# A change to a kernel

A Trainium2 kernel in raw Bass for eight cores. Each change is traced through the code before it is run; then its result is given, and at the end why.

## The inputs

From the reference program:

~~~python
D_MODEL = 1024
BATCH = 8
SEQ = 2048
DEPTH = 2
DEC_BATCH = 128
DEC_SEQ = 1
PAST_LEN = 8192
N_A_LAYERS = DEPTH // 2
N_B_LAYERS = DEPTH - N_A_LAYERS
CHUNK = 128
A_WIDTH = 2 * D_MODEL
A_GROUPS = 8
A_GROUP_DIM = A_WIDTH // A_GROUPS
HEAD_DIM = 64
N_HEADS = D_MODEL // HEAD_DIM
N_KV_HEADS = 4
GQA_GROUP = N_HEADS // N_KV_HEADS
WINDOW = 128
Q_BLOCK = 128
ROT_DIM = HEAD_DIM // 4
ROPE_THETA = 500000.0
EPS = 1e-5
BUF_LEN = min(WINDOW, PAST_LEN)
def setup_inputs(seed: int = 0) -> dict:
    key = jax.random.key(seed)
    ks = jax.random.split(key, 20)
    f32 = jnp.float32
    nrm = lambda k, shape, scale: jax.random.normal(k, shape, f32) * scale
    return {
        'x_prompt': nrm(ks[0], (BATCH, SEQ, D_MODEL), 1.0),
        'x_sample': nrm(ks[1], (DEC_BATCH, DEC_SEQ, D_MODEL), 1.0),
        'cache_k': nrm(ks[2], (DEC_BATCH, BUF_LEN, N_KV_HEADS, HEAD_DIM), 1.0),
        'cache_v': nrm(ks[3], (DEC_BATCH, BUF_LEN, N_KV_HEADS, HEAD_DIM), 1.0),
        'norm_a': 1.0 + nrm(ks[4], (N_A_LAYERS, D_MODEL), 0.1),
        'w_in_a': nrm(ks[5], (N_A_LAYERS, D_MODEL, 3 * A_WIDTH), D_MODEL ** -0.5),
        'v_norm_a': 1.0 + nrm(ks[6], (N_A_LAYERS, A_WIDTH), 0.1),
        'w_s_a': nrm(ks[7], (N_A_LAYERS, A_GROUPS, CHUNK, CHUNK), CHUNK ** -0.5),
        'b_s_a': 1.0 + nrm(ks[8], (N_A_LAYERS, A_GROUPS, CHUNK), 0.1),
        'w_out_a': nrm(ks[9], (N_A_LAYERS, A_WIDTH, D_MODEL), A_WIDTH ** -0.5),
        'kv_norm': 1.0 + nrm(ks[10], (D_MODEL,), 0.1),
        'w_kv': nrm(ks[11], (D_MODEL, 2 * N_KV_HEADS * HEAD_DIM), D_MODEL ** -0.5),
        'norm_b': 1.0 + nrm(ks[12], (N_B_LAYERS, D_MODEL), 0.1),
        'w_in_b': nrm(ks[13], (N_B_LAYERS, D_MODEL, 2 * N_HEADS * HEAD_DIM), D_MODEL ** -0.5),
        'sinks_b': nrm(ks[14], (N_B_LAYERS, N_HEADS), 1.0),
        'w_out_b': nrm(ks[15], (N_B_LAYERS, N_HEADS * HEAD_DIM, D_MODEL), (N_HEADS * HEAD_DIM) ** -0.5),
        'final_norm': 1.0 + nrm(ks[16], (D_MODEL,), 0.1),
    }
~~~

## The kernel

This version passes the check below. Parts that the changes do not touch are left out, as marked.

~~~python
import contextlib
import numpy as np
import concourse.bass as bass
import concourse.mybir as mybir
from concourse.bass_utils import run_bass_kernel_spmd
F32 = mybir.dt.float32
BF16 = mybir.dt.bfloat16
AF = mybir.ActivationFunctionType
ALU = mybir.AluOpType
AX = mybir.AxisListType
NCORES = 8
D = 1024
SEQ = 2048
NT = SEQ // 128
NS = 16
AW = 2048
EPS = 1e-5
NEG = -1.0e30
LN2 = 0.6931471805599453
class Region:
    def __init__(self, lo, hi):
        self.lo = lo
        self.hi = hi
    def take(self, n):
        at = self.lo
        self.lo += -(-n // 32) * 32
        assert self.lo <= self.hi, (self.lo, self.hi)
        return at
    def split(self, n):
        at = self.take(n)
        return Region(at, at + n)
class Count:
    def __init__(self, sem):
        self.sem = sem
        self.n = 0
    def up(self, ins):
        ins.then_inc(self.sem, 1)
        self.n += 1
        return self.n
def n_x(blk, c):
    return c + 1 if blk == 0 else 5 + (blk - 1) * 4 + c + 1
def n_v(blk, cb, c):
    return cb * 5 + c + 1 if blk == 0 else 20 + (blk - 1) * 16 + cb * 4 + c + 1
n_h = n_x
def u_hn(blk, c):
    return 2 * blk + c // 2 + 1 + (1 if blk > 0 and c % 2 == 0 else 0)
def n_cc(blk, cc):
    return blk * 16 + cc + 1
def n_z(blk, cc):
    return cc + 1 if blk == 0 else 17 + (blk - 1) * 16 + cc + 1
def n_o(blk, c, db):
    return 2 * c + db + 1 if blk == 0 else 10 + (blk - 1) * 8 + 2 * c + db + 1
def n_b(t):
    return 1 if t == 0 else 2 if t == NT else t + 2
def n_th(t, j):
    return 2 * (n_b(t) - 1) + j + 1
def y_n(t):
    return t + 1
SAMPLE_AT = {1: "tS", 2: "kS0", 3: "kS1", 4: "kS2", 5: "kS3", 6: "sS", 7: "pT", 8: "pm", 9: "oS", 10: "out0", 11: "out1"}
def build_program():
    nc = bass.Bass("TRN2", target_bir_lowering=False)
    V, S, G, P, SP = nc.vector, nc.scalar, nc.gpsimd, nc.tensor, nc.sync
    def din(name, shape):
        return nc.dram_tensor(name, list(shape), F32, kind="ExternalInput").ap()
    def dout(name, shape):
        return nc.dram_tensor(name, list(shape), F32, kind="ExternalOutput").ap()
# ... lines 67 to 97 left out
    nav = dout("nav", [NS, AW])
    h1s = nc.dram_tensor("h1s", [SEQ + 128, D], F32).ap()
    hns = nc.dram_tensor("hns", [SEQ + 128, D], BF16).ap()
    es = contextlib.ExitStack()
    with es:
        base = -(-nc.sbuf_base // 64) * 64
        top = nc.sbuf_top - 64
        es.enter_context(nc.sbuf_tensor("arena", [128, (nc.sbuf_top - base) // 128 * 32], F32))
        def sem(name):
            return es.enter_context(nc.semaphore(name))
        def sb(name, shape, dt, rg):
            n = 4 if dt == F32 else 2
            for s in shape[1:]:
                n *= s
            return nc.alloc_sbuf_tensor_at("sb_" + name, list(shape), dt, offset=rg.take(n))
        rg = Region(base, top)
        rc = rg.split(1408)
        WA = [None] * 12
# ... lines 116 to 119 left out
        bk = [es.enter_context(nc.psum_tensor(f"ps_bk{i}", [128, 512], F32)) for i in range(8)]
        bkT = [b[:].bitcast(BF16).rearrange("p (k t) -> p k t", k=8) for b in bk]
        identb = sb("identb", [128, 128], BF16, rc)
# ... lines 123 to 130 left out
        ssvs = sb("ssvs", [128, 4], F32, rc)
        sv4 = sb("sv4", [128, 4], F32, rc)
        rsv4 = sb("rsv4", [128, 4], F32, rc)
        ssv1 = sb("ssv1", [128, 1], F32, rc)
        tmv = sb("tmv", [128, 1], F32, rc)
        rsv = sb("rsv", [128, 1], F32, rc)
# ... lines 137 to 139 left out
        mhalf = sb("mhalf", [128, 4], F32, rc)
        hTsm = sb("hTsm", [128, 8, NS], BF16, rc)
        ra = Region(rg.lo, top)
        WO = [sb(f"WO{i}", [128, 16, 512], BF16, ra) for i in range(2)]
        wsTm = sb("wsTm", [128, 8, 128], BF16, ra)
        cmask = sb("cmask", [128, 128], BF16, ra)
        btile = sb("btile", [128, 8, 128], BF16, ra)
        bs0 = sb("bs0", [128, 8], F32, ra)
        w00 = sb("w00", [128, 8], F32, ra)
# ... lines 149 to 155 left out
        wsss = sb("wsss", [128, 8, NS], BF16, ra)
# ... lines 157 to 167 left out
        gvrow = wo1f[:, 0:AW]
        vf32 = wo1f[:, AW:2 * AW]
        WB = [WA[4], WA[5], WA[6], WA[7], WA[0]]
        WOB = [WA[8], WA[1]]
# ... lines 172 to 236 left out
        sSb = pD[:, 0:258].rearrange("p (a k) -> p a k", a=2)
        d_ident, d_ga, d_xss, d_gvrow, d_nav = (sem(n) for n in ("d_ident", "d_ga", "d_xss", "d_gvrow", "d_nav"))
        d_small = sem("d_small")
        d_xs = [sem(f"d_xs{i}") for i in range(2)]
        d_x0 = [sem(f"d_x0{i}") for i in range(4)]
        d_wa = [sem(f"d_wa{i}") for i in range(12)]
        d_wo = [sem(f"d_wo{i}") for i in range(2)]
        d_mix = sem("d_mix")
        d_hs = [sem(f"d_hs{i}") for i in range(2)]
        d_h1 = [sem(f"d_h1_{i}") for i in range(2)]
        d_h1s = sem("d_h1s")
        d_hn = [sem(f"d_hn{i}") for i in range(2)]
        d_hTS = sem("d_hTS")
# ... lines 250 to 257 left out
        pe_x, pe_v, pe_g, pe_u, pe_gs, pe_z, pe_o = (sem("pe_" + n) for n in ("x", "v", "g", "u", "gs", "z", "o"))
        act_sq, act_xn = sem("act_sq"), sem("act_xn")
        act_vsq, act_silu, act_vf = sem("act_vsq"), sem("act_silu"), sem("act_vf")
        pool_xm, pool_xr, pool_rv = sem("pool_xm"), sem("pool_xr"), sem("pool_rv")
        dve_xT, dve_v, dve_sv, dve_svm, dve_wss, dve_cm = (
            sem("dve_" + n) for n in ("xT", "v", "sv", "svm", "wss", "cm"))
        dve_y1, dve_zz, dve_h, dve_smp, dve_yTs, dve_nav = (sem("dve_" + n) for n in ("y1", "zz", "h", "smp", "yTs", "nav"))
# ... lines 265 to 279 left out
        w_in_v = w_in_a.rearrange("(k p) c -> p k c", p=128)
        w_out_v = w_out_a.rearrange("(k p) c -> p k c", p=128)
# ... lines 282 to 284 left out
        def sp_program():
            SP.dma_start(out=x0[0][:], in_=xp[0:128, :]).then_inc(d_x0[0], 16)
            SP.dma_start(out=gaT[:], in_=gaT_d[:, :]).then_inc(d_ga, 16)
            SP.dma_start(out=x0[1][:], in_=xp[128:256, :]).then_inc(d_x0[1], 16)
            SP.dma_start(out=x0[2], in_=xp[256:384, :]).then_inc(d_x0[2], 16)
            SP.dma_start(out=x0[3], in_=xp[384:512, :]).then_inc(d_x0[3], 16)
            SP.dma_start(out=hsA[0][0:NS, :], in_=xsm[:, :]).then_inc(d_xss, 16)
            SP.dma_start(out=gvrow[0:NS, :], in_=gv_row.partition_broadcast(NS)).then_inc(d_gvrow, 16)
            SP.dma_start(out=gvT[:], in_=gvT_d[:, :]).then_inc(d_small, 16)
            SP.dma_start(out=bs0[:], in_=bs0_d.partition_broadcast(128)).then_inc(d_small, 16)
            SP.dma_start(out=w00[:], in_=w00_d.partition_broadcast(128)).then_inc(d_small, 16)
            SP.dma_start(out=gkvT[:], in_=gkvT_d[:, :]).then_inc(d_small, 16)
            SP.dma_start(out=gbT[:], in_=gbT_d[:, :]).then_inc(d_small, 16)
            def store_hn(blk, c):
                r0 = SEQ if c == 4 else (blk * 4 + c) * 128
                n = NS if c == 4 else 128
                SP.wait_ge(act_hn, n_h(blk, c))
                SP.dma_start(out=hns[r0:r0 + n, :], in_=hn[c % 2][0:n, :]).then_inc(d_hn[c % 2], 16)
            for blk in range(4):
                if blk > 0:
                    store_hn(blk - 1, 2)
                    store_hn(blk - 1, 3)
                if blk == 0:
                    SP.wait_ge(dve_nav, 1)
                    SP.dma_start(out=nav[:, :], in_=vf32[0:NS, :]).then_inc(d_nav, 16)
                if blk < 3:
                    for c in range(2):
                        r0 = ((blk + 1) * 4 + c) * 128
                        SP.wait_ge(act_xn, n_x(blk, 2 + c))
                        SP.dma_start(out=xs[c][:], in_=xp[r0:r0 + 128, :]).then_inc(d_xs[c], 16)
                for c in range(2):
                    r0 = (blk * 4 + c) * 128
                    if blk == 0:
                        SP.wait_ge(pe_z, n_z(0, 16))
                        SP.wait_ge(act_xn, n_x(0, 4))
                    else:
                        SP.wait_ge(d_h1[c], nth(2 * blk))
# ... lines 322 to 342 left out
            def load_hT(t):
                if t >= 3:
                    SP.wait_ge(pe_b[4], n_b(t - 3))
                SP.dma_start_transpose(out=hTb[t % 3][:], in_=hns[t * 128:(t + 1) * 128, :]).then_inc(d_hTb[t % 3], 16)
                if t >= 3:
                    SP.wait_ge(pool_rot, n_b(t - 3))
                SP.dma_start(out=rope[t % 3][:], in_=rope_d[t * 128:(t + 1) * 128, :]).then_inc(d_rope[t % 3], 16)
            def load_h1(t):
                if t >= 4:
                    SP.wait_ge(act_yn, y_n(t - 4))
                SP.dma_start(out=hsB[t % 4][:], in_=h1s[t * 128:(t + 1) * 128, :]).then_inc(d_hsB[t % 4], 16)
            def store_y(t):
                SP.wait_ge(pool_out, y_n(t))
                SP.dma_start(out=yp[t * 128:(t + 1) * 128, :], in_=yn[t % 2][:]).then_inc(d_y[t % 2], 16)
# ... lines 357 to 376 left out
            for t in range(NT + 2):
# ... lines 378 to 397 left out
                if t == 14:
                    SP.wait_ge(pool_yS, 1)
                    SP.dma_start(out=ysm[:, :], in_=hsS[0:NS, :]).then_inc(d_ys, 16)
            SP.wait_ge(d_nav, 16)
            SP.wait_ge(d_nkp, 32)
            SP.wait_ge(d_cpy, nth(2 * NS))
# ... lines 404 to 407 left out
        def pe_program():
            def x_T(blk, c):
                n = NS if c == 4 else 128
                P.wait_ge(act_xn, n_x(blk, c))
                if n_x(blk, c) == 1:
                    P.wait_ge(d_ident, 16)
                else:
                    P.wait_ge(dve_xT, n_x(blk, c) - 1)
                src = xsn[c % 2]
                for k in range(8):
                    ins = P.transpose(bkT[6][:, k, 0:n], src[0:n, k * 128:(k + 1) * 128], identb[0:n, 0:n])
                ins.then_inc(pe_x, 1)
            def v_part(blk, cb, c):
# ... lines 421 to 423 left out
                if blk == 0 and c == 0:
                    P.wait_ge(d_wa[4 + cb], 16)
                if blk > 0 and cb == 0:
                    P.wait_ge(dve_h, n_o(blk - 1, 2 + c // 2, c % 2))
                    if blk == 1 and c < 2:
                        P.wait_ge(dve_h, n_o(0, 4, c))
                if i > 4:
                    P.wait_ge(dve_v, i - 4)
                n = NS if c == 4 else 128
                pt = bk[(i - 1) % 4]
                for k in range(8):
                    lhs = xTs[:, k, :] if c == 4 else xT[:, k, c * 128:(c + 1) * 128]
                    ins = P.matmul(pt[0:n, :], lhs, WA[4 + cb][:, k, :], start=(k == 0), stop=(k == 7))
                ins.then_inc(pe_v, 1)
            def gate_up(blk, cc):
                co = (cc % 4) * 128
                wu, wg = WA[cc // 4], WA[8 + cc // 4]
                pg, pu = bk[cc % 2], bk[2 + cc % 2]
                if blk == 0 and cc % 4 == 0:
                    P.wait_ge(d_wa[8 + cc // 4], 16)
                if cc < 2:
                    P.wait_ge(dve_v, n_v(blk, 3, 4 if blk == 0 else 3))
                else:
                    P.wait_ge(act_silu, n_cc(blk, cc - 2) + (1 if blk else 0))
                for k in range(8):
                    ins = P.matmul(pg[:], wg[:, k, co:co + 128], xT[:, k, :], start=(k == 0), stop=(k == 7))
                ins.then_inc(pe_g, 1)
                if blk == 0 and cc % 4 == 0:
                    P.wait_ge(d_wa[cc // 4], 16)
                if cc >= 2:
                    P.wait_ge(dve_y1, n_cc(blk, cc - 2))
                for k in range(8):
                    ins = P.matmul(pu[:], wu[:, k, co:co + 128], xT[:, k, :], start=(k == 0), stop=(k == 7))
                ins.then_inc(pe_u, 1)
                if blk == 0:
                    for o, w in ((0, wg), (16 * NS, wu)):
# ... lines 460 to 463 left out
            def mix(blk, cc):
                pz = bk[4 + cc % 2]
                if cc == 0:
                    P.wait_ge(dve_wss, blk + 1)
                if cc >= 2:
                    P.wait_ge(dve_zz, n_cc(blk, cc - 2))
                for c in range(4):
                    ins = P.matmul(pz[:, c * 128:(c + 1) * 128], vraw[c][:, cc * 128:(cc + 1) * 128], wss[c][:, cc // 2, :],
                                   start=True, stop=True)
                ins.then_inc(pe_z, 1)
            def out_part(blk, c, db):
                i = n_o(blk, c, db)
                n = NS if c == 4 else 128
                pt = bk[(2 * c + db) % 4]
                if c < 2:
                    if 2 * c + db < 2:
                        P.wait_ge(act_silu, n_cc(blk, 15) + (1 if blk else 0))
                    else:
                        P.wait_ge(dve_y1, n_cc(blk, 15))
                else:
                    P.wait_ge(dve_h, i - 4)
                if blk == 0 and c == 0:
                    P.wait_ge(d_wo[db], 16)
                if c == 4 and db == 0:
                    P.wait_ge(dve_yTs, 1)
                for cc in range(16):
                    if c == 0 and db == 0:
                        P.wait_ge(pool_y, n_cc(blk, cc))
                    lhs = yTs[:, cc, :] if c == 4 else yT[:, cc, c * 128:(c + 1) * 128]
                    ins = P.matmul(pt[0:n, :], lhs, WO[db][:, cc, :], start=(cc == 0), stop=(cc == 15))
                ins.then_inc(pe_o, 1)
            for blk in range(4):
# ... lines 496 to 513 left out
                if blk == 0:
                    P.wait_ge(dve_smp, 2)
                    P.wait_ge(dve_zz, n_cc(0, 14))
                    for cc in range(16):
                        ins = P.matmul(bk[4][:, cc * NS:(cc + 1) * NS], vraws[0:NS, cc * 128:(cc + 1) * 128],
                                       wsss[0:NS, cc // 2, :], start=True, stop=True)
                    ins.then_inc(pe_z, 1)
                for c in range(4):
                    out_part(blk, c, 0)
                    if blk < 3 and c != 1:
                        x_T(blk + 1, c)
                    out_part(blk, c, 1)
                    if blk < 3 and c == 0:
                        x_T(blk + 1, 1)
# ... lines 528 to 578 left out
            def k_T(t):
                P.wait_ge(pool_rot, n_b(t))
                P.wait_ge(act_kx, n_b(t))
                P.wait_ge(act_b2, n_b(t))
                for p in range(2):
                    ins = P.transpose(bkT[7][:, p, :], qk[t % 2][:, 16 + 2 * p:18 + 2 * p, :].rearrange("p h d -> p (h d)"), identb[:])
                ins.then_inc(pe_kT, 1)
            def q_T(t):
                P.wait_ge(pool_rot, n_b(t))
                P.wait_ge(act_b2, n_b(t))
                P.wait_ge(act_b1, n_b(t))
                P.wait_ge(dve_sg, n_th(NT if t == 0 else t, 0))
                for m in range(8):
                    ins = P.transpose(bkT[4][:, m, :], qk[t % 2][:, 2 * m:2 * m + 2, :].rearrange("p h d -> p (h d)"), identb[:])
                ins.then_inc(pe_qT, 1)
# ... lines 594 to 609 left out
            def p_T(s):
                P.wait_ge(act_e, s + 1)
                if s == 0:
                    P.wait_ge(dve_h, n_o(3, 3, 1))
                elif (s - 1) % 4 == 3:
                    P.wait_ge(act_PT, s // 4)
                else:
                    P.wait_ge(dve_PT, (s - 1) // 4 * 3 + (s - 1) % 4 + 1)
                for h in range(4):
                    for b in range(2):
                        ins = P.transpose(bkT[2][:, 2 * h + b, :], Pb[s % 2][:, h, b * 128:(b + 1) * 128], identb[:])
                ins.then_inc(pe_PT, 1)
# ... lines 622 to 637 left out
            def og_T(t):
                P.wait_ge(pool_og, 2 * t + 2)
                if t + 2 < NT:
                    P.wait_ge(act_b1, n_b(t + 2))
                if t > 0:
                    P.wait_ge(dve_add, 2 * (t - 1) + 1)
                for m in range(8):
                    ins = P.transpose(bkT[6][:, m, :], og[t % 2][:, m * 128:(m + 1) * 128], identb[:])
                ins.then_inc(pe_ogT, 1)
            def out(t, db):
                P.wait_ge(act_ogT, t + 1)
                if t == 0:
                    P.wait_ge(d_wa[8 if db == 0 else 1], 32)
                if db == 1:
                    if t + 2 < NT:
                        P.wait_ge(dve_qT, t + 3)
                    else:
                        P.wait_ge(dve_add, 2 * (t - 1) + 2)
                for m in range(8):
                    ins = P.matmul([pC, pA][db][:], ogT[t % 2][:, m, :], WOB[db][:, m, :], start=(m == 0), stop=(m == 7))
                ins.then_inc(pe_out, 1)
# ... lines 659 to 774 left out
            def x_norm(blk, c):
                n = NS if c == 4 else 128
                src = hsA[0] if c == 4 else x0[c] if blk == 0 else xs[c % 2]
                S.wait_ge(pool_xr, n_x(blk, c))
                S.activation(out=xsn[c % 2][0:n, :], in_=src[0:n, :], func=AF.Copy, scale=rsx[0:n, c % 2:c % 2 + 1]).then_inc(act_xn, 1)
# ... lines 780 to 795 left out
            def h_norm(blk, c):
                i = n_h(blk, c)
                n = NS if c == 4 else 128
                S.wait_ge(dve_h, n_o(blk, c, 1))
                if u_hn(blk, c) > 1:
                    S.wait_ge(d_hn[c % 2], nth(u_hn(blk, c) - 1))
                S.activation(out=hn[c % 2][0:n, :], in_=hsA[c % 2][0:n, :], func=AF.Square, accum_out=ssh[0:n, :]).then_inc(act_hsq, 1)
                S.wait_ge(pool_rs, i)
                S.activation(out=hn[c % 2][0:n, :], in_=hsA[c % 2][0:n, :], func=AF.Copy, scale=rsh[0:n, 0:1]).then_inc(act_hn, 1)
# ... lines 805 to 872 left out
            def tanh(t, j):
                n = NS if t == NT else 128
                S.wait_ge(pe_b[3 + j], n_b(t))
                if n_b(t) > 1:
                    S.wait_ge(dve_sg, n_th(t, j) - 2)
                S.activation(out=th[j][0:n, :], in_=pj[3 + j][0:n, :], func=AF.Tanh, scale=0.5).then_inc(act_th, 1)
            def exps(t, g):
                s = 4 * t + g
                S.wait_ge(dve_nm, s + 1)
                if s >= 2:
                    S.wait_ge(pe_PT, s - 1)
                for h in range(4):
                    ins = S.activation(out=Pb[s % 2][:, h, :], in_=Sm[s % 2][:, h, :], func=AF.Exp, scale=-1.0,
                                       bias=nm[t % 2][:, 4 * g + h:4 * g + h + 1])
                ins.then_inc(act_e, 1)
            def sink_e(t, half):
                hs = slice(8 * half, 8 * half + 8)
                S.wait_ge(pool_sm, 2 * t + half + 1)
                if t >= 2:
                    S.wait_ge(dve_den, 2 * (t - 2) + half + 1)
                S.activation(out=esk[t % 2][:, hs], in_=sm[t % 2][:, hs], func=AF.Exp).then_inc(act_es, 1)
            def y_sq(t):
                S.wait_ge(dve_add, 2 * t + 2)
                if t >= 2:
                    S.wait_ge(d_y[t % 2], nth(t // 2))
                S.activation(out=yn[t % 2][:], in_=hsB[t % 4][:], func=AF.Square, accum_out=ssy[:]).then_inc(act_ysq, 1)
            def y_norm(t):
                S.wait_ge(pool_yr, t + 1)
                S.activation(out=yn[t % 2][:], in_=hsB[t % 4][:], func=AF.Copy, scale=rsy[:, 0:1]).then_inc(act_yn, 1)
            def og_T(t):
                S.wait_ge(pe_ogT, t + 1)
                if t >= 2:
                    S.wait_ge(pe_out, 2 * (t - 2) + 2)
                S.activation(out=ogT[t % 2][:], in_=bkT[6], func=AF.Copy).then_inc(act_ogT, 1)
# ... lines 907 to 961 left out
        def dve_program():
            def x_T(blk, c):
                n = NS if c == 4 else 128
                dst = xTs[:] if c == 4 else xT[:, :, c * 128:(c + 1) * 128]
                V.wait_ge(pe_x, n_x(blk, c))
                if blk == 0 and c == 0:
                    V.wait_ge(d_ga, 16)
                V.tensor_tensor(out=dst, in0=bkT[6][:, :, 0:n], in1=gaT[:].unsqueeze(2).broadcast_to([128, 8, n]),
                                op=ALU.mult).then_inc(dve_xT, 1)
            def v_cast(blk, cb, c):
                i = n_v(blk, cb, c)
                cs = slice(cb * 512, (cb + 1) * 512)
                V.wait_ge(act_vsq, i)
                if c == 4:
                    V.tensor_copy(out=vraws[0:NS, cs], in_=bk[(i - 1) % 4][0:NS, :]).then_inc(dve_v, 1)
                else:
                    V.tensor_copy(out=vraw[c][:, cs], in_=bk[(i - 1) % 4][:]).then_inc(dve_v, 1)
            def zz(blk, cc):
                V.wait_ge(pe_z, n_z(blk, cc))
                if n_cc(blk, cc) > 2:
                    V.wait_ge(pool_y, n_cc(blk, cc) - 2)
                if blk > 0 and cc == 0:
                    V.wait_ge(d_hn[1], nth(u_hn(blk - 1, 3)))
                V.scalar_tensor_tensor(
                    out=zzb[cc % 2][:].rearrange("p (c i) -> p c i", c=4),
                    in0=bk[4 + cc % 2][:].rearrange("p (c i) -> p c i", c=4), scalar=gvT[:, cc:cc + 1],
                    in1=btile[:, cc // 2, :].unsqueeze(1).broadcast_to([128, 4, 128]),
                    op0=ALU.mult, op1=ALU.add).then_inc(dve_zz, 1)
            def h_add(blk, c, db):
                n = NS if c == 4 else 128
                hc = slice(db * 512, (db + 1) * 512)
                V.wait_ge(pe_o, n_o(blk, c, db))
                if db == 0:
                    if c == 4:
                        V.wait_ge(d_xss, 32)
                    else:
                        V.wait_ge(d_hs[c % 2], nth(2 * blk + c // 2 + 1))
                hb = hsA[0] if c == 4 else hsA[c % 2]
                V.tensor_tensor(out=hb[0:n, hc], in0=bk[(2 * c + db) % 4][0:n, :], in1=hb[0:n, hc],
                                op=ALU.add).then_inc(dve_h, 1)
            def fold(j):
                V.wait_ge(d_wa[(4, 5, 6, 7, 0)[j]], 32)
                if j == 0:
                    V.wait_ge(d_small, 80)
                for k in range(8):
                    gb, gk = gbT[:, k:k + 1], gkvT[:, k:k + 1]
                    w = WB[j]
                    if j == 0:
                        wq = w[:, k, 0:320].rearrange("p (x c) -> p x c", x=2)[:, :, 0:128]
                        V.tensor_scalar(out=wq, in0=wq, scalar1=gb, scalar2=None, op0=ALU.mult)
                        V.tensor_scalar(out=w[:, k, 128:160], in0=w[:, k, 128:160], scalar1=gk, scalar2=None, op0=ALU.mult)
                        ins = V.tensor_scalar(out=w[:, k, 288:512], in0=w[:, k, 288:512], scalar1=gk, scalar2=None, op0=ALU.mult)
                    elif j <= 2:
                        V.tensor_scalar(out=w[:, k, 0:384], in0=w[:, k, 0:384], scalar1=gb, scalar2=None, op0=ALU.mult)
                        ins = V.tensor_scalar(out=w[:, k, 384:512], in0=w[:, k, 384:512], scalar1=gk, scalar2=None, op0=ALU.mult)
                    else:
                        ins = V.tensor_scalar(out=w[:, k, :], in0=w[:, k, :], scalar1=gb, scalar2=None, op0=ALU.mult)
                ins.then_inc(dve_wg, 1)
            for blk in range(4):
                if blk == 0:
                    for c in range(5):
                        x_T(0, c)
                    for c in range(5):
                        v_cast(0, 0, c)
                    V.wait_ge(d_mix, 48)
                    V.tensor_tensor(out=wsTm[:], in0=wsTm[:], in1=cmask[:].unsqueeze(1).broadcast_to([128, 8, 128]),
                                    op=ALU.mult).then_inc(dve_cm, 1)
                    for cb in range(1, 4):
                        for c in range(5):
                            v_cast(0, cb, c)
                else:
                    for cb in range(4):
                        for c in range(4):
                            v_cast(blk, cb, c)
                V.wait_ge(act_vsq, n_v(blk, 3, 4 if blk == 0 else 3))
                n = blk + 1 + (1 if blk else 0)
                V.reduce_sum(out=sv4[:], in_=ssv[:].rearrange("p (c b) -> p c b", c=4), axis=AX.X).then_inc(dve_sv, 1)
                V.wait_ge(dve_sv, n)
                V.tensor_scalar(out=sv4[:], in0=sv4[:], scalar1=1.0 / AW, scalar2=EPS, op0=ALU.mult,
                                op1=ALU.add).then_inc(dve_svm, 1)
                V.wait_ge(pool_rv, n)
                if blk == 0:
                    V.wait_ge(dve_cm, 1)
                for c in range(4):
                    ins = V.tensor_scalar(out=wss[c][:], in0=wsTm[:], scalar1=rsv4[:, c:c + 1], scalar2=None, op0=ALU.mult)
                ins.then_inc(dve_wss, 1)
                if blk == 0:
                    V.reduce_sum(out=ssv1[0:NS, :], in_=ssvs[0:NS, :], axis=AX.X).then_inc(dve_sv, 1)
                    V.wait_ge(dve_sv, 2)
                    V.tensor_scalar(out=tmv[0:NS, :], in0=ssv1[0:NS, :], scalar1=1.0 / AW, scalar2=EPS, op0=ALU.mult,
                                    op1=ALU.add).then_inc(dve_svm, 1)
                    V.wait_ge(pool_rv, 2)
                    V.wait_ge(d_small, 80)
                    V.wait_ge(d_gvrow, 16)
                    V.tensor_tensor(out=wsss[0:NS], in0=identb[0:NS, 0:NS].unsqueeze(1).broadcast_to([NS, 8, NS]),
                                    in1=w00[0:NS].unsqueeze(2).broadcast_to([NS, 8, NS]), op=ALU.mult).then_inc(dve_smp, 1)
                    V.wait_ge(dve_smp, 1)
                    V.tensor_scalar(out=wsss[0:NS], in0=wsss[0:NS], scalar1=rsv[0:NS, 0:1], scalar2=None,
                                    op0=ALU.mult).then_inc(dve_smp, 1)
                    V.wait_ge(act_vf, 4)
                    V.scalar_tensor_tensor(out=vf32[0:NS, :], in0=vf32[0:NS, :], scalar=rsv[0:NS, 0:1], in1=gvrow[0:NS, :],
                                           op0=ALU.mult, op1=ALU.mult).then_inc(dve_nav, 1)
                for cc in range(16):
                    V.wait_ge(pe_u, n_cc(blk, cc))
                    V.wait_ge(act_silu, n_cc(blk, cc) + (1 if blk else 0))
                    V.tensor_tensor(out=yT[:, cc, :], in0=bk[2 + cc % 2][:], in1=sgb[cc % 2][:], op=ALU.mult).then_inc(dve_y1, 1)
                    if cc > 0:
                        zz(blk, cc - 1)
                    if blk == 3 and cc in (8, 12):
                        fold(cc // 4 - 2)
                zz(blk, 15)
                if blk == 0:
                    w = 16 * NS
                    v3 = lambda ap: ap.rearrange("p (c t) -> p c t", c=16)
                    V.wait_ge(act_silu, 17)
                    V.tensor_tensor(out=sgb[0][:, 0:w], in0=bk[7][:, w:2 * w], in1=sgb[0][:, 0:w], op=ALU.mult).then_inc(dve_smp, 1)
                    V.wait_ge(pe_z, n_z(0, 16))
                    V.wait_ge(pool_y, 15)
                    V.tensor_tensor(out=v3(zzb[0][:, 0:w]), in0=v3(bk[4][:, 0:w]),
                                    in1=gvT[:].unsqueeze(2).broadcast_to([128, 16, NS]), op=ALU.mult).then_inc(dve_smp, 1)
                    V.wait_ge(dve_smp, 4)
                    V.tensor_tensor(out=zzb[0][:, 0:w].rearrange("p (g r) -> p g r", g=8),
                                    in0=zzb[0][:, 0:w].rearrange("p (g r) -> p g r", g=8),
                                    in1=bs0[:].unsqueeze(2).broadcast_to([128, 8, 2 * NS]), op=ALU.add).then_inc(dve_smp, 1)
                    V.wait_ge(dve_smp, 5)
                    V.tensor_tensor(out=yTs[:].rearrange("p c t -> p (c t)"), in0=zzb[0][:, 0:w], in1=sgb[0][:, 0:w],
                                    op=ALU.mult).then_inc(dve_yTs, 1)
                for c in range(4):
                    h_add(blk, c, 0)
                    if blk < 3 and c != 1:
                        x_T(blk + 1, c)
                    h_add(blk, c, 1)
                    if blk < 3 and c == 0:
                        x_T(blk + 1, 1)
# ... lines 1096 to 1100 left out
            def gate(t, j):
                n = NS if t == NT else 128
                dst = sgS if t == NT else sg[t % 2]
                cs = slice(512 * j, 512 * j + 512)
                V.wait_ge(act_th, n_th(t, j))
                if 2 <= t < NT:
                    V.wait_ge(pool_sgr, 2 * (t - 2) + j + 1)
                V.scalar_tensor_tensor(out=dst[0:n, cs], in0=th[j][0:n, :], scalar=1.0, in1=pj[3 + j][0:n, :], op0=ALU.add,
                                       op1=ALU.mult).then_inc(dve_sg, 1)
            def k_T(t):
                V.wait_ge(pe_kT, t + 1)
                if t == 0:
                    V.wait_ge(pool_set, 1)
                if t >= 2:
                    V.wait_ge(pe_S, 4 * (t - 2) + 4)
                V.tensor_copy(out=kTr[:, :, t % 3, :], in_=bkT[7][:, 0:2, :]).then_inc(dve_kT, 1)
            def q_T(t):
                V.wait_ge(pe_qT, t + 1)
                if t >= 2:
                    V.wait_ge(pe_S, 4 * (t - 2) + 4)
                V.tensor_copy(out=qT[t % 2][:], in_=bkT[4]).then_inc(dve_qT, 1)
# ... lines 1122 to 1134 left out
            def p_T(s):
                V.wait_ge(pe_PT, s + 1)
                if s >= 2:
                    V.wait_ge(pe_PV, s - 1)
                V.tensor_copy(out=PTb[s % 2][:], in_=bkT[2]).then_inc(dve_PT, 1)
# ... lines 1140 to 1154 left out
            def add(t, db):
                hc = slice(db * 512, (db + 1) * 512)
                V.wait_ge(pe_out, 2 * t + db + 1)
                if db == 0:
                    V.wait_ge(d_hsB[t % 4], nth(t // 4 + 1))
                V.tensor_tensor(out=hsB[t % 4][:, hc], in0=[pC, pA][db][:], in1=hsB[t % 4][:, hc], op=ALU.add).then_inc(dve_add, 1)
# ... lines 1161 to 1222 left out
            V.tensor_scalar(out=sinkl[:], in0=sink[:], scalar1=LN2, scalar2=None, op0=ALU.add)
            V.tensor_scalar(out=sinkcn[:], in0=sinkc[:], scalar1=-1.0, scalar2=None, op0=ALU.mult).then_inc(dve_set, 1)
            for t in (0, NT):
                gate(t, 0)
# ... lines 1227 to 1254 left out
        def pool_program():
            def load_wa(i):
                G.dma_start(out=WA[i][:], in_=w_in_v[:, :, i * 512:(i + 1) * 512]).then_inc(d_wa[i], 16)
            def x_rs(blk, c):
                i = n_x(blk, c)
                n = NS if c == 4 else 128
                G.wait_ge(act_sq, i)
                col = slice(c % 2, c % 2 + 1)
                G.tensor_scalar(out=tmx[0:n, col], in0=ssx[0:n, col], scalar1=1.0 / D, scalar2=EPS, op0=ALU.mult,
                                op1=ALU.add).then_inc(pool_xm, 1)
                G.wait_ge(pool_xm, i)
                G.tensor_tensor(out=rsx[0:n, col], in0=tmx[0:n, col], in1=mhalf[0:n, 0:1], op=ALU.pow).then_inc(pool_xr, 1)
            def v_rs(blk):
                G.wait_ge(dve_svm, blk + 1 + (1 if blk else 0))
                G.tensor_tensor(out=rsv4[:], in0=sv4[:], in1=mhalf[:], op=ALU.pow).then_inc(pool_rv, 1)
            G.memset(mhalf[:], -0.5).then_inc(pool_c, 1)
            G.dma_start(out=identb[:], in_=ident_d[:, :]).then_inc(d_ident, 16)
            load_wa(4)
            load_wa(5)
            G.wait_ge(pool_c, 1)
            x_rs(0, 0)
            load_wa(6)
            x_rs(0, 1)
            load_wa(7)
            x_rs(0, 2)
            G.dma_start(out=cmask[:], in_=cmask_d[:, :]).then_inc(d_mix, 16)
            G.dma_start(out=wsTm[:].rearrange("p g i -> p (g i)"), in_=wsT_d[:, :]).then_inc(d_mix, 16)
            x_rs(0, 3)
            G.dma_start(out=btile[:].rearrange("p g i -> p (g i)"), in_=bs_d.partition_broadcast(128)).then_inc(d_mix, 16)
            load_wa(0)
            x_rs(0, 4)
            for i in (8, 1, 9, 2, 10, 3, 11):
                load_wa(i)
            G.dma_start(out=WO[0][:], in_=w_out_v[:, :, 0:512]).then_inc(d_wo[0], 16)
            v_rs(0)
            G.wait_ge(dve_svm, 2)
            G.tensor_tensor(out=rsv[0:NS, :], in0=tmv[0:NS, :], in1=mhalf[0:NS, 0:1], op=ALU.pow).then_inc(pool_rv, 1)
            G.wait_ge(d_nav, 16)
            G.dma_start(out=WO[1][:], in_=w_out_v[:, :, 512:1024]).then_inc(d_wo[1], 16)
            def h_rs(blk, c):
                i = n_h(blk, c)
                n = NS if c == 4 else 128
                G.wait_ge(act_hsq, i)
                G.tensor_scalar(out=msh[0:n, :], in0=ssh[0:n, :], scalar1=1.0 / D, scalar2=EPS, op0=ALU.mult,
                                op1=ALU.add).then_inc(pool_ms, 1)
                G.wait_ge(pool_ms, i)
                G.tensor_tensor(out=rsh[0:n, :], in0=msh[0:n, :], in1=mhalf[0:n, 0:1], op=ALU.pow).then_inc(pool_rs, 1)
            def mul_y(blk, cc):
                G.wait_ge(dve_zz, n_cc(blk, cc))
                G.tensor_tensor(out=yT[:, cc, :], in0=zzb[cc % 2][:], in1=yT[:, cc, :], op=ALU.mult).then_inc(pool_y, 1)
            for blk in range(4):
                if blk > 0:
                    v_rs(blk)
                if blk == 3:
                    G.wait_ge(pe_v, n_v(3, 3, 3))
                    for j in range(4):
                        G.dma_start(out=WB[j][:], in_=w_b_v[:, :, j * 512:(j + 1) * 512]).then_inc(d_wa[4 + j], 16)
                for cc in range(16):
                    if cc > 0:
                        mul_y(blk, cc - 1)
                    if blk < 3 and cc in (5, 9):
                        x_rs(blk + 1, cc // 4 - 1)
                    if blk == 3 and cc == 4:
                        G.wait_ge(pe_u, n_cc(3, 3))
                        G.dma_start(out=WB[4][:], in_=w_b_v[:, :, 2048:2560]).then_inc(d_wa[0], 16)
                        G.wait_ge(pe_g, n_cc(3, 3))
                        G.dma_start(out=WOB[0][:], in_=w_outb_v[:, :, 0:512]).then_inc(d_wa[8], 16)
                    if blk == 3 and cc == 8:
                        G.wait_ge(pe_u, n_cc(3, 7))
                        G.dma_start(out=WOB[1][:], in_=w_outb_v[:, :, 512:1024]).then_inc(d_wa[1], 16)
                mul_y(blk, 15)
                for c in range(4):
                    t = blk * 4 + c
                    if blk < 3 and c < 2:
                        x_rs(blk + 1, c + 2)
                    G.wait_ge(dve_h, n_o(blk, c, 1))
                    G.dma_start(out=h1s[t * 128:(t + 1) * 128, :], in_=hsA[c % 2][:]).then_inc(d_h1[c % 2], 16)
                    h_rs(blk, c)
                if blk == 0:
                    G.wait_ge(dve_h, n_o(0, 4, 1))
                    G.dma_start(out=h1s[SEQ:SEQ + NS, :], in_=hsA[0][0:NS, :]).then_inc(d_h1s, 16)
                    h_rs(0, 4)
            G.wait_ge(pe_o, n_o(3, 3, 1))
            G.memset(kTr[:, :, 2, :], 0.0)
            G.memset(va[2][:, :, 0:64], 0.0)
# ... lines 1340 to 1342 left out
            def rotary(t):
# ... lines 1344 to 1354 left out
                G.tensor_tensor(out=rA[0:n].rearrange("p x h d -> p (x h) d"), in0=x[0:n].rearrange("p (h d) -> p h d", d=8),
                                in1=rp[0:n, 0:8].unsqueeze(1).broadcast_to([n, 40, 8]), op=ALU.mult).then_inc(pool_ra, 1)
                for w in range(2):
                    G.tensor_tensor(out=rB[0:n, w], in0=x[0:n, 160 * w:160 * w + 160].rearrange("p (h d) -> p h d", d=8),
# ... lines 1359 to 1367 left out
            def sink_m(t, half):
                hs = slice(8 * half, 8 * half + 8)
                G.wait_ge(dve_nm, 4 * t + 2 * half + 2)
                if t >= 2:
                    G.wait_ge(act_es, 2 * (t - 2) + half + 1)
                G.tensor_tensor(out=sm[t % 2][:, hs], in0=nm[t % 2][:, hs], in1=sinkl[:, hs], op=ALU.add).then_inc(pool_sm, 1)
            def weigh(t, half):
                i = 2 * t + half + 1
# ... lines 1376 to 1391 left out
            def y_rs(t):
                G.wait_ge(act_ysq, t + 1)
                G.tensor_scalar(out=msy[:], in0=ssy[:], scalar1=1.0 / D, scalar2=EPS, op0=ALU.mult, op1=ALU.add).then_inc(pool_ym, 1)
                G.wait_ge(pool_ym, t + 1)
                G.tensor_tensor(out=rsy[:], in0=msy[:], in1=mhalf[:, 0:1], op=ALU.pow).then_inc(pool_yr, 1)
            def y_out(t):
                G.wait_ge(act_yn, t + 1)
                if t == 0:
                    G.wait_ge(d_gf, 16)
                G.tensor_tensor(out=yn[t % 2][:], in0=yn[t % 2][:], in1=gfrow[:], op=ALU.mult).then_inc(pool_out, 1)
# ... lines 1402 to 1456 left out
    cmask = (j <= i).astype(np.float32)
# ... lines 1458 to 1464 left out
def _head_order():
    return np.array([4 * (2 * (c // 4) + half) + c % 4 for c in range(8) for half in range(2)])
_NC_CACHE = {}
def kernel(x_prompt, x_sample, cache_k, cache_v, norm_a, w_in_a, v_norm_a, w_s_a, b_s_a, w_out_a,
# ... lines 1469 to 1480 left out
    shared = dict(
# ... lines 1482 to 1486 left out
        w00=f(np.asarray(w_s_a)[0, :, 0, 0]), bs=f(np.asarray(b_s_a)[0].reshape(-1)),
        bs0=f(np.asarray(b_s_a)[0, :, 0]), sinks=f(np.asarray(sinks_b).reshape(-1)[ho]),
        sinkc=f(np.tile(np.asarray(sinks_b).reshape(-1)[ho].reshape(2, 8).T, (NS, 1))),
# ... lines 1490 to 1506 left out
    R = res.results
# ... lines 1508 to 1513 left out
    nav = np.concatenate([R[c]["nav"] for c in range(NCORES)]).reshape(1, 128, 1, AW).astype(np.float32)
    return (y_prompt, y_sample, nk_p, nv_p, nk_s, nv_s, nav)
~~~

## The check

Each version is built for the chip and then run in the instruction-level simulator with its race detector on. The run must end, and the outputs must be finite and agree with the reference within bounds. A version can fail by a data race, a semaphore race, a deadlock, NaN or inf, wrong values, a read of memory that it has not written, or a refusal by the build. The simulator fills memory that was never written with NaN and refuses most reads of bytes that still belong to an earlier tile.

## Change 1, to the kernel above

~~~diff
--- before.py
+++ after.py
@@ -49,6 +49,8 @@
 def n_z(blk, cc):
     return cc + 1 if blk == 0 else 17 + (blk - 1) * 16 + cc + 1
 def n_o(blk, c, db):
+    if blk == 0 and c < 2:
+        return 2 * db + c + 1
     return 2 * c + db + 1 if blk == 0 else 10 + (blk - 1) * 8 + 2 * c + db + 1
 def n_b(t):
     return 1 if t == 0 else 2 if t == NT else t + 2
@@ -240,6 +242,7 @@
         d_xs = [sem(f"d_xs{i}") for i in range(2)]
         d_x0 = [sem(f"d_x0{i}") for i in range(4)]
         d_wa = [sem(f"d_wa{i}") for i in range(12)]
+        d_wa8b, d_wa0b = sem("d_wa8b"), sem("d_wa0b")
         d_wo = [sem(f"d_wo{i}") for i in range(2)]
         d_mix = sem("d_mix")
         d_hs = [sem(f"d_hs{i}") for i in range(2)]
@@ -289,6 +292,7 @@
             SP.dma_start(out=x0[2], in_=xp[256:384, :]).then_inc(d_x0[2], 16)
             SP.dma_start(out=x0[3], in_=xp[384:512, :]).then_inc(d_x0[3], 16)
             SP.dma_start(out=hsA[0][0:NS, :], in_=xsm[:, :]).then_inc(d_xss, 16)
+            SP.wait_ge(d_wa[4], 16)
             SP.dma_start(out=gvrow[0:NS, :], in_=gv_row.partition_broadcast(NS)).then_inc(d_gvrow, 16)
             SP.dma_start(out=gvT[:], in_=gvT_d[:, :]).then_inc(d_small, 16)
             SP.dma_start(out=bs0[:], in_=bs0_d.partition_broadcast(128)).then_inc(d_small, 16)
@@ -305,13 +309,15 @@
                     store_hn(blk - 1, 2)
                     store_hn(blk - 1, 3)
                 if blk == 0:
-                    SP.wait_ge(dve_nav, 1)
-                    SP.dma_start(out=nav[:, :], in_=vf32[0:NS, :]).then_inc(d_nav, 16)
+                    SP.wait_ge(pe_v, n_v(0, 3, 4))
                 if blk < 3:
                     for c in range(2):
                         r0 = ((blk + 1) * 4 + c) * 128
                         SP.wait_ge(act_xn, n_x(blk, 2 + c))
                         SP.dma_start(out=xs[c][:], in_=xp[r0:r0 + 128, :]).then_inc(d_xs[c], 16)
+                if blk == 0:
+                    SP.wait_ge(dve_nav, 1)
+                    SP.dma_start(out=nav[:, :], in_=vf32[0:NS, :]).then_inc(d_nav, 16)
                 for c in range(2):
                     r0 = (blk * 4 + c) * 128
                     if blk == 0:
@@ -441,6 +447,8 @@
                 pg, pu = bk[cc % 2], bk[2 + cc % 2]
                 if blk == 0 and cc % 4 == 0:
                     P.wait_ge(d_wa[8 + cc // 4], 16)
+                if blk == 0 and cc == 2:
+                    P.wait_ge(d_wa8b, 16)
                 if cc < 2:
                     P.wait_ge(dve_v, n_v(blk, 3, 4 if blk == 0 else 3))
                 else:
@@ -450,6 +458,8 @@
                 ins.then_inc(pe_g, 1)
                 if blk == 0 and cc % 4 == 0:
                     P.wait_ge(d_wa[cc // 4], 16)
+                if blk == 0 and cc == 2:
+                    P.wait_ge(d_wa0b, 16)
                 if cc >= 2:
                     P.wait_ge(dve_y1, n_cc(blk, cc - 2))
                 for k in range(8):
@@ -472,7 +482,6 @@
                                    start=True, stop=True)
                 ins.then_inc(pe_z, 1)
             def out_part(blk, c, db):
-                i = n_o(blk, c, db)
                 n = NS if c == 4 else 128
                 pt = bk[(2 * c + db) % 4]
                 if c < 2:
@@ -481,7 +490,7 @@
                     else:
                         P.wait_ge(dve_y1, n_cc(blk, 15))
                 else:
-                    P.wait_ge(dve_h, i - 4)
+                    P.wait_ge(dve_h, n_o(blk, c - 2, db))
                 if blk == 0 and c == 0:
                     P.wait_ge(d_wo[db], 16)
                 if c == 4 and db == 0:
@@ -518,7 +527,14 @@
                         ins = P.matmul(bk[4][:, cc * NS:(cc + 1) * NS], vraws[0:NS, cc * 128:(cc + 1) * 128],
                                        wsss[0:NS, cc // 2, :], start=True, stop=True)
                     ins.then_inc(pe_z, 1)
-                for c in range(4):
+                if blk == 0:
+                    out_part(0, 0, 0)
+                    x_T(1, 0)
+                    out_part(0, 1, 0)
+                    out_part(0, 0, 1)
+                    x_T(1, 1)
+                    out_part(0, 1, 1)
+                for c in range(2 if blk == 0 else 0, 4):
                     out_part(blk, c, 0)
                     if blk < 3 and c != 1:
                         x_T(blk + 1, c)
@@ -1017,15 +1033,28 @@
                     else:
                         ins = V.tensor_scalar(out=w[:, k, :], in0=w[:, k, :], scalar1=gb, scalar2=None, op0=ALU.mult)
                 ins.then_inc(dve_wg, 1)
+            def sample_v():
+                V.reduce_sum(out=ssv1[0:NS, :], in_=ssvs[0:NS, :], axis=AX.X).then_inc(dve_sv, 1)
+                V.wait_ge(dve_sv, 2)
+                V.tensor_scalar(out=tmv[0:NS, :], in0=ssv1[0:NS, :], scalar1=1.0 / AW, scalar2=EPS, op0=ALU.mult,
+                                op1=ALU.add).then_inc(dve_svm, 1)
+                V.wait_ge(pool_rv, 2)
+                V.wait_ge(d_small, 80)
+                V.wait_ge(d_gvrow, 16)
+                V.tensor_tensor(out=wsss[0:NS], in0=identb[0:NS, 0:NS].unsqueeze(1).broadcast_to([NS, 8, NS]),
+                                in1=w00[0:NS].unsqueeze(2).broadcast_to([NS, 8, NS]), op=ALU.mult).then_inc(dve_smp, 1)
+                V.wait_ge(dve_smp, 1)
+                V.tensor_scalar(out=wsss[0:NS], in0=wsss[0:NS], scalar1=rsv[0:NS, 0:1], scalar2=None,
+                                op0=ALU.mult).then_inc(dve_smp, 1)
+                V.wait_ge(act_vf, 4)
+                V.scalar_tensor_tensor(out=vf32[0:NS, :], in0=vf32[0:NS, :], scalar=rsv[0:NS, 0:1], in1=gvrow[0:NS, :],
+                                       op0=ALU.mult, op1=ALU.mult).then_inc(dve_nav, 1)
             for blk in range(4):
                 if blk == 0:
                     for c in range(5):
                         x_T(0, c)
                     for c in range(5):
                         v_cast(0, 0, c)
-                    V.wait_ge(d_mix, 48)
-                    V.tensor_tensor(out=wsTm[:], in0=wsTm[:], in1=cmask[:].unsqueeze(1).broadcast_to([128, 8, 128]),
-                                    op=ALU.mult).then_inc(dve_cm, 1)
                     for cb in range(1, 4):
                         for c in range(5):
                             v_cast(0, cb, c)
@@ -1039,34 +1068,24 @@
                 V.wait_ge(dve_sv, n)
                 V.tensor_scalar(out=sv4[:], in0=sv4[:], scalar1=1.0 / AW, scalar2=EPS, op0=ALU.mult,
                                 op1=ALU.add).then_inc(dve_svm, 1)
+                if blk == 0:
+                    V.wait_ge(d_small, 80)
+                    V.wait_ge(d_mix, 48)
+                    V.tensor_tensor(out=wsTm[:], in0=wsTm[:], in1=cmask[:].unsqueeze(1).broadcast_to([128, 8, 128]),
+                                    op=ALU.mult).then_inc(dve_cm, 1)
+                    V.wait_ge(dve_cm, 1)
                 V.wait_ge(pool_rv, n)
-                if blk == 0:
-                    V.wait_ge(dve_cm, 1)
                 for c in range(4):
                     ins = V.tensor_scalar(out=wss[c][:], in0=wsTm[:], scalar1=rsv4[:, c:c + 1], scalar2=None, op0=ALU.mult)
                 ins.then_inc(dve_wss, 1)
-                if blk == 0:
-                    V.reduce_sum(out=ssv1[0:NS, :], in_=ssvs[0:NS, :], axis=AX.X).then_inc(dve_sv, 1)
-                    V.wait_ge(dve_sv, 2)
-                    V.tensor_scalar(out=tmv[0:NS, :], in0=ssv1[0:NS, :], scalar1=1.0 / AW, scalar2=EPS, op0=ALU.mult,
-                                    op1=ALU.add).then_inc(dve_svm, 1)
-                    V.wait_ge(pool_rv, 2)
-                    V.wait_ge(d_small, 80)
-                    V.wait_ge(d_gvrow, 16)
-                    V.tensor_tensor(out=wsss[0:NS], in0=identb[0:NS, 0:NS].unsqueeze(1).broadcast_to([NS, 8, NS]),
-                                    in1=w00[0:NS].unsqueeze(2).broadcast_to([NS, 8, NS]), op=ALU.mult).then_inc(dve_smp, 1)
-                    V.wait_ge(dve_smp, 1)
-                    V.tensor_scalar(out=wsss[0:NS], in0=wsss[0:NS], scalar1=rsv[0:NS, 0:1], scalar2=None,
-                                    op0=ALU.mult).then_inc(dve_smp, 1)
-                    V.wait_ge(act_vf, 4)
-                    V.scalar_tensor_tensor(out=vf32[0:NS, :], in0=vf32[0:NS, :], scalar=rsv[0:NS, 0:1], in1=gvrow[0:NS, :],
-                                           op0=ALU.mult, op1=ALU.mult).then_inc(dve_nav, 1)
                 for cc in range(16):
                     V.wait_ge(pe_u, n_cc(blk, cc))
                     V.wait_ge(act_silu, n_cc(blk, cc) + (1 if blk else 0))
                     V.tensor_tensor(out=yT[:, cc, :], in0=bk[2 + cc % 2][:], in1=sgb[cc % 2][:], op=ALU.mult).then_inc(dve_y1, 1)
                     if cc > 0:
                         zz(blk, cc - 1)
+                    if blk == 0 and cc == 1:
+                        sample_v()
                     if blk == 3 and cc in (8, 12):
                         fold(cc // 4 - 2)
                 zz(blk, 15)
@@ -1086,7 +1105,14 @@
                     V.wait_ge(dve_smp, 5)
                     V.tensor_tensor(out=yTs[:].rearrange("p c t -> p (c t)"), in0=zzb[0][:, 0:w], in1=sgb[0][:, 0:w],
                                     op=ALU.mult).then_inc(dve_yTs, 1)
-                for c in range(4):
+                if blk == 0:
+                    h_add(0, 0, 0)
+                    x_T(1, 0)
+                    h_add(0, 1, 0)
+                    h_add(0, 0, 1)
+                    x_T(1, 1)
+                    h_add(0, 1, 1)
+                for c in range(2 if blk == 0 else 0, 4):
                     h_add(blk, c, 0)
                     if blk < 3 and c != 1:
                         x_T(blk + 1, c)
@@ -1277,20 +1303,18 @@
             x_rs(0, 1)
             load_wa(7)
             x_rs(0, 2)
+            G.dma_start(out=WA[8][:, :, 0:256], in_=w_in_v[:, :, 4096:4352]).then_inc(d_wa[8], 16)
+            G.dma_start(out=WA[0][:, :, 0:256], in_=w_in_v[:, :, 0:256]).then_inc(d_wa[0], 16)
+            x_rs(0, 3)
             G.dma_start(out=cmask[:], in_=cmask_d[:, :]).then_inc(d_mix, 16)
             G.dma_start(out=wsTm[:].rearrange("p g i -> p (g i)"), in_=wsT_d[:, :]).then_inc(d_mix, 16)
-            x_rs(0, 3)
             G.dma_start(out=btile[:].rearrange("p g i -> p (g i)"), in_=bs_d.partition_broadcast(128)).then_inc(d_mix, 16)
-            load_wa(0)
             x_rs(0, 4)
-            for i in (8, 1, 9, 2, 10, 3, 11):
+            G.dma_start(out=WA[8][:, :, 256:512], in_=w_in_v[:, :, 4352:4608]).then_inc(d_wa8b, 16)
+            G.dma_start(out=WA[0][:, :, 256:512], in_=w_in_v[:, :, 256:512]).then_inc(d_wa0b, 16)
+            for i in (9, 1, 10, 2, 11, 3):
                 load_wa(i)
             G.dma_start(out=WO[0][:], in_=w_out_v[:, :, 0:512]).then_inc(d_wo[0], 16)
-            v_rs(0)
-            G.wait_ge(dve_svm, 2)
-            G.tensor_tensor(out=rsv[0:NS, :], in0=tmv[0:NS, :], in1=mhalf[0:NS, 0:1], op=ALU.pow).then_inc(pool_rv, 1)
-            G.wait_ge(d_nav, 16)
-            G.dma_start(out=WO[1][:], in_=w_out_v[:, :, 512:1024]).then_inc(d_wo[1], 16)
             def h_rs(blk, c):
                 i = n_h(blk, c)
                 n = NS if c == 4 else 128
@@ -1303,15 +1327,20 @@
                 G.wait_ge(dve_zz, n_cc(blk, cc))
                 G.tensor_tensor(out=yT[:, cc, :], in0=zzb[cc % 2][:], in1=yT[:, cc, :], op=ALU.mult).then_inc(pool_y, 1)
             for blk in range(4):
-                if blk > 0:
-                    v_rs(blk)
+                v_rs(blk)
                 if blk == 3:
                     G.wait_ge(pe_v, n_v(3, 3, 3))
                     for j in range(4):
                         G.dma_start(out=WB[j][:], in_=w_b_v[:, :, j * 512:(j + 1) * 512]).then_inc(d_wa[4 + j], 16)
                 for cc in range(16):
+                    if blk == 0 and cc == 2:
+                        G.wait_ge(dve_svm, 2)
+                        G.tensor_tensor(out=rsv[0:NS, :], in0=tmv[0:NS, :], in1=mhalf[0:NS, 0:1], op=ALU.pow).then_inc(pool_rv, 1)
                     if cc > 0:
                         mul_y(blk, cc - 1)
+                    if blk == 0 and cc == 4:
+                        G.wait_ge(d_nav, 16)
+                        G.dma_start(out=WO[1][:], in_=w_out_v[:, :, 512:1024]).then_inc(d_wo[1], 16)
                     if blk < 3 and cc in (5, 9):
                         x_rs(blk + 1, cc // 4 - 1)
                     if blk == 3 and cc == 4:
~~~

### Trace

1. Hunks in order.
- `n_o`: for block 0 and c < 2 the count becomes `2 * db + c + 1`.
- Semaphores `d_wa8b` and `d_wa0b` are new.
- SP: `d_wa[4]` is awaited before `gvrow`; block 0 awaits `pe_v` 20, loads `xs`, then stores `nav`.
- `gate_up`: two waits at cc 2.
- `out_part`: for c >= 2 it waits on `n_o(blk, c - 2, db)`.
- PE and DVE: block 0's first four output parts run (0,0),(1,0),(0,1),(1,1), with `x_T(1,0)` and `x_T(1,1)` between.
- DVE: `sample_v` moves to cc 1, the mask multiply moves after `dve_svm`, and `d_small` is awaited earlier.
- Pool: WA[8] and WA[0] load in halves, the mask loads come later, `rsv` moves to cc 2, and the WO[1] load moves to cc 4.

2. `n_o`, block 0: (0,0)=1, (1,0)=2, (0,1)=3, (1,1)=4, (2,0)=5, (2,1)=6, (3,0)=7, (3,1)=8, (4,0)=9, (4,1)=10. PE and DVE both issue the first four in that order, so `pe_o` and `dve_h` count as `n_o` says. Blocks 1 to 3 keep the old formula, starting at 11.

3. Banks in `out_part`, `pt = bk[(2 * c + db) % 4]`: (0,0) is 0, (1,0) is 2, (0,1) is 1, (1,1) is 3. Is each free? Banks 0 and 1 held `pg`, released by `act_silu` 16; banks 2 and 3 held `pu`, released by `dve_y1` 16. The test `2 * c + db < 2` still picks the right wait for each part. For (2,0), bank 0, the wait is `n_o(0,0,0)` = 1, the add that empties bank 0. (2,1), bank 1, waits for 3, which is `h_add(0,0,1)`. (3,0), bank 2, waits for 2; (3,1), bank 3, waits for 4; (4,0) waits for 5 and (4,1) for 6. In later blocks i - 4 equals the new expression: (2,0) of block 1 is 15 and waits for 11. Each wait names the reader of the same bank.

4. Weights in the new order. (0,0) awaits `d_wo[0]`, and (1,0) reads WO[0] later on the same queue. (0,1) awaits `d_wo[1]` before (1,1) reads WO[1]. The `pool_y` waits sit in (0,0), first on PE, and cover all of `yT`.

5. Readers of the new `dve_h` values. Pool's `G.wait_ge(dve_h, n_o(blk, c, 1))` is 3 for c 0; by then the two halves of hsA[0] are both written (counts 1 and 3). For c 1 it is 4, after 2 and 4. `h_norm` uses the same numbers. `v_part` in block 1 waits on (2,·), (3,·) and (4,·), whose values did not move.

6. Can the interleave block? PE runs out(0,0), x_T(1,0), out(1,0), out(0,1), x_T(1,1), out(1,1); DVE mirrors it. `x_T(1,1)` on PE needs `dve_xT` 6, which DVE makes as its second item. `h_add(0,1,0)` needs `d_hs[1]`, whose SP load waits for `pe_z` 17 and `act_xn` 5, both earlier. If ACT, whose order is left out, places `h_norm(0,0)` before `x_norm(1,1)`, it needs `dve_h` 3, which comes before `x_T(1,1)` on DVE and rests only on PE work before `x_T(1,1)`. Pool's wait for 3 follows `x_rs(1,2)`, as its wait for 2 did. No cycle appears.

7. Weight halves. `w_in_v[:, :, 4096:4352]` is WA[8] columns 0:256, since 8 * 512 = 4096; 4352:4608 is the rest. WA[0] takes 0:256 and 256:512. At cc 0 and 1, `co` is 0 and 128, inside the first half; cc 2 and 3 use 256 and 384. PE awaits `d_wa8b` before the gate matmuls of cc 2 and `d_wa0b` before the up matmuls. The sample matmuls in `gate_up` are partly left out; they stand after both waits. The list 9,1,10,2,11,3 with 4 to 7 completes the twelve tiles.

8. Could the second half satisfy a wait on `d_wa[8]` or `d_wa[0]`? It has its own semaphore, so those two still reach 16 here and 32 after block 3's reload. The `fold` wait on `d_wa[0]` 32 and `out`'s on `d_wa[8]` 32 hold. The reloads follow `pe_u` and `pe_g` of block 3, hence PE's waits on the half loads. The Trainium skill's DMA page warns against two DMAs in flight sharing a semaphore; only `d_mix` and `d_small` do that, and their waits are for the full totals 48 and 80.

9. Does the earlier WA[8] or WA[0] write hit x0[2] or x0[3]? Those views are defined in lines left out. No printed line puts them in WA.

10. DVE in block 0. After `dve_svm` 1 it awaits `d_small` 80 and `d_mix` 48, multiplies `wsTm`, awaits `dve_cm` 1, then `pool_rv` 1, and writes `wss`. Neither DMA total depends on later DVE work. `zz(0,0)` now runs before `sample_v`: its `gvT` is covered by the new `d_small` wait, its `btile` by `d_mix`. Same-engine reads are guarded by `dve_cm`, `dve_sv` and `dve_smp`, as the Trainium skill's VectorE page requires.

11. Is `sample_v` at cc 1 a deadlock with Pool? DVE: y1(0), y1(1), zz(0,0) giving `dve_zz` 1, then `dve_sv` 2, `dve_svm` 2, and a wait on `pool_rv` 2. Pool: `v_rs(0)` gives `pool_rv` 1, cc 1 runs `mul_y(0,0)` on `dve_zz` 1, cc 2 awaits `dve_svm` 2 and makes `pool_rv` 2 before `mul_y(0,1)`. DVE is released. Block 1 uses n = 3 on `dve_sv`, `dve_svm` and `pool_rv`, still right. `ssvs` was awaited with `act_vsq` 20, and `dve_smp` still counts 1, 2, then 3 to 5.

12. WO[1] holds `gvrow` and `vf32`. Chain: DVE's multiply reads both, `dve_nav` 1, SP stores, `d_nav` 16, Pool at cc 4 loads WO[1]. Before cc 4's wait Pool needs only `dve_zz` 4, and after it PE needs WO[1] only at out(0,0,1). SP reaches the store through `d_wa[4]`, `pe_v` 20 and `act_xn` 3 and 4, none of which depends on `nav`. Pool's first `load_wa(4)` depends on nothing from SP.

13. `xs` now loads before `dve_nav`. Does it lose an order? `act_xn` 3 and 4 still guard both slots, and `pe_v` 20 is added. `x_sq` is left out; with the load ahead of the store, its wait on `d_xs` cannot hang on `act_silu` 2 through `nav`. Nothing printed gives `xs` bytes that `sample_v` reads.

14. Forecast: counts, banks and chains all close. The riskiest new access is the WO[1] load amid the channel loop, over `gvrow` and `vf32`; `G.wait_ge(d_nav, 16)` closes it. The remaining doubt is hidden aliases of x0 and `xs` and ACT's hidden order. The version is expected to pass.

Verdict before the run: it passes the check (chance of passing: 85 in 100).

### Result

The version passed the check. It also gave the right result on a Trainium2 chip.

## Why change 1 passed

A near version failed with a data race:

~~~text
RaceCondition: Single-core race (core 0)
READ(sb_gvT_57) without proper synchronization with prior op WRITE(sb_gvT_57) that updates d_small to 16, but this READ only waited on d_small >= 0. The prior op is SDMA packets on HWDGE queue of SP (qSPDynamicHW) engines 0,1,2,3,4,5,6,7,8,9,10,11,12,13,14,15 (#7 on engine 0).
Prior Instruction I-208 :  SP DMACopy out=[dt.float32@sb_gvT_57_set:[[16, 128], [1, 16]]] in=[dt.float32@gvT_set:[[16, 128], [1, 16]]] queue=qSPDynamicHW mode=Copy oob_is_err=True cce_op=AluOpType.bypass single_packet=False ant_dge_precooked=True  update:S[d_small]+=16
[cut]
~~~

From that version to this one:

~~~diff
--- before.py
+++ after.py
@@ -1070,4 +1070,5 @@
                                 op1=ALU.add).then_inc(dve_svm, 1)
                 if blk == 0:
+                    V.wait_ge(d_small, 80)
                     V.wait_ge(d_mix, 48)
                     V.tensor_tensor(out=wsTm[:], in0=wsTm[:], in1=cmask[:].unsqueeze(1).broadcast_to([128, 8, 128]),
~~~

The easiest place to break was the move of the sample block. In the old kernel, DVE's sample block contained `V.wait_ge(d_small, 80)` and ran before the channel loop. So it also protected `scalar=gvT[:, cc:cc + 1]` in `zz`. Now `sample_v()` runs at cc 1, after `zz(blk, cc - 1)`, that is, after zz(0,0). Its own `d_small` wait comes too late for that read.

The added `V.wait_ge(d_small, 80)` stands before the mask multiply, ahead of the channel loop on DVE's queue. SP issues five loads on `d_small`, gvT the first, so 80 is the full total. The Trainium skill's DMA page states the rule: only the full count shows that the data has landed.

The near version differs by that line alone. Its message names a READ of `sb_gvT_57` that had waited on `d_small >= 0` against SP's write I-208. The reader's instruction is not printed, but in the near version zz(0,0) is the only printed read of gvT with no `d_small` wait before it; every other printed one follows `sample_v`. The passing version ran clean in the simulator and on a chip. The near version on a chip: not run.

The other moves close too: `dve_svm` 2 lets Pool make `pool_rv` 2, and `G.wait_ge(d_nav, 16)` keeps WO[1] off `vf32` and `gvrow`.

The trace in hindsight. The forecast was right. Step 10 decided it: it saw zz(0,0) now run before `sample_v` and named the new `d_small` wait. Step 14 ranked the WO[1] load as riskiest instead, though the near version shows the gvT read.

Step 12 is false in "needs only `dve_zz` 4": Pool also awaits `dve_svm` 2 at cc 2 (step 11 has it). Step 8's "only `d_mix` and `d_small` do that" is unsupported: SP awaits `d_nkp` at 32 and `d_cpy` at nth(2*NS), and their issuing lines are left out.

Steps 6, 9 and 13 rested on left-out ACT order, aliases and `x_sq`; the pass settles them for the check's run.

To carry over. When a block containing a DMA wait is moved later on an engine's queue, check each read that now precedes it and relied on that wait, including reads of other buffers counted on the same semaphore.
